# A change to a kernel

A Trainium2 kernel in raw Bass. Each change is traced through the code before it is run; then its result is given, and at the end why.

## The inputs

From the reference program:

~~~python
D_MODEL = 1024
BATCH = 1
SEQ = 1024
DEPTH = 1
DEC_BATCH = 8
DEC_SEQ = 1
PAST_LEN = 4096
PAGE_SIZE = 128
N_META = 16
SSD_HEADS = 8
SSD_HEAD_DIM = 64
SSD_WIDTH = SSD_HEADS * SSD_HEAD_DIM
SSD_GROUPS = 2
D_STATE = 64
CONV_W = 4
CONV_DIM = SSD_WIDTH + 2 * SSD_GROUPS * D_STATE
SSD_CHUNK = 128
MLA_HEADS = 8
QK_NOPE = 64
QK_ROPE = 32
QK_DIM = QK_NOPE + QK_ROPE
V_DIM = 64
MLA_WIDTH = MLA_HEADS * V_DIM
Q_LORA = 384
KV_LORA = 256
ROPE_THETA = 10000.0
Q_BLOCK = 128
ATTN_SCALE = QK_DIM ** -0.5
D_FF = -(-8 * D_MODEL // (3 * 256)) * 256
EPS = 1e-6
IN_COLS = SSD_WIDTH + CONV_DIM + SSD_HEADS + Q_LORA + KV_LORA + QK_ROPE
IN_SPLITS = (SSD_WIDTH, SSD_WIDTH + CONV_DIM, SSD_WIDTH + CONV_DIM + SSD_HEADS,
             SSD_WIDTH + CONV_DIM + SSD_HEADS + Q_LORA, IN_COLS - QK_ROPE)
kernel_name = 'hybrid_ssd_mla_meta_decoder_step'
~~~

The reference program's inputs, by name, type and shape:

~~~text
x_prompt: float32 [1, 1024, 1024]
x_sample: float32 [8, 1, 1024]
cache_kv_latent: float32 [1, 320, 128, 256]
cache_k_rope: float32 [1, 320, 128, 32]
state_conv: float32 [1, 8, 3, 768]
state_ssm: float32 [1, 8, 8, 64, 64]
page_table: int32 [8, 32]
meta_tokens: float32 [16, 1024]
attn_norm_g: float32 [1, 1024]
w_in: float32 [1, 1024, 1960]
conv_w: float32 [1, 4, 768]
conv_b: float32 [1, 768]
dt_bias: float32 [1, 8]
a_log: float32 [1, 8]
d_skip: float32 [1, 8]
ssd_norm_g: float32 [1, 512]
q_norm_g: float32 [1, 384]
w_uq: float32 [1, 384, 768]
kv_norm_g: float32 [1, 256]
w_ukv: float32 [1, 256, 1024]
q_head_g_nope: float32 [1, 64]
q_head_g_rope: float32 [1, 16]
k_head_g_nope: float32 [1, 64]
k_head_g_rope: float32 [1, 16]
mla_out_g: float32 [1, 512]
w_out: float32 [1, 1024, 1024]
ffn_norm_g: float32 [1, 1024]
w_gate: float32 [1, 1024, 2816]
w_up: float32 [1, 1024, 2816]
w_down: float32 [1, 2816, 1024]
~~~

## The kernel

This version passes the check below. Parts that the changes do not touch are left out, as marked.

~~~python
import math
from collections import namedtuple
from contextlib import ExitStack
import concourse.bass as bass
from concourse import mybir
F32 = mybir.dt.float32
F32R = mybir.dt.float32r
I32 = mybir.dt.int32
ALU = mybir.AluOpType
ACT = mybir.ActivationFunctionType
AXX = mybir.AxisListType.X
RMAX = bass.bass_isa.ReduceOp.max
# ... lines 13 to 154 left out
    S = {n: sem(n) for n in names}
# ... lines 156 to 991 left out
        def split_product(dst, hi, lo, w_hi, w_lo, name, before=None):
# ... lines 993 to 1703 left out
        self.S = {n: sem(n) for n in names}
# ... lines 1705 to 1756 left out
        S, ps, ssq, sraw, rs, steps = self.S, self.ps, self.ssq[p], self.sraw[p], self.rs, self.dve_steps
# ... lines 1758 to 1797 left out
        S, steps, row = self.S, self.dve_steps, lambda i: self.mg[:, i, :]
# ... lines 1799 to 1879 left out
    S, pool_steps, dve_steps = d.S, d.pool_steps, d.dve_steps
# ... lines 1881 to 2275 left out
    S = {x: sem(f"{x}_then_{THEN[x][0]}" if x in THEN else x) for x in names}
# ... lines 2277 to 2451 left out
            if i == 2:
                dve.wait_ge(d.stored, 32)
                keep_norms(0)
            keep_norms(i - 1)
            if i < LAST:
                residual(i)
    @block.tensor
    def _(pe):
        def turn_ssd(i):
            R = rows(i)
            rows_loaded(pe, i)
            after(pe, "mv0_ready", i)
            for k in range(4):
                ins = pe.transpose(ps[:, 0, k * P:k * P + R], ys[i % 2][0:R, k * P:(k + 1) * P], ident[0:R, 0:R])
            out(ins, "ysT_ready")
        def turn_att(i):
            R = rows(i)
            pe.wait_ge(S["at_normed"], i + 1)
            after(pe, "mv1_ready", i)
            for k in range(4):
                ins = pe.transpose(ps[:, 1, k * P:k * P + R], at[i % 2][0:R, k * P:(k + 1) * P], ident[0:R, 0:R])
            out(ins, "atT_ready")
        def turn_norms(i):
            R = rows(i)
            pe.wait_ge(S["n_ready"], i + 1)
            for j, name in enumerate(("nTa", "nTb")):
                after(pe, name + "_copied", i)
                for k in range(4):
                    ins = pe.transpose(ps[:, 6 + j, k * P:k * P + R], n[i % 2][0:R, (4 * j + k) * P:(4 * j + k + 1) * P],
                                       ident[0:R, 0:R])
                out(ins, name + "_ready")
        def between(i, k):
            if i == 0 and k == 6:
                d.max_turned(pe, NS - 1)
            if i == 1 and k == 0:
                d.max_spread(pe, NS - 1)
            if i == 1 and k == 3:
                d.weigh(pe, NS - 1, 1)
            if i == 1 and k == 5:
                d.gather_output(pe, NS - 1)
            if i == 1 and k == 7:
                d.up(pe)
            if k == (4 if i == 0 else 2) and i < LAST:
                turn_ssd(i + 1)
                turn_att(i + 1)
            if i == 2 and k == 4:
                pe.wait_ge(d.S["att_done"], 1)
                turn_norms(0)
            if i == 2 and k == 6 or i > 2 and k == 4:
                turn_norms(i - 1)
        def project(i):
            R = rows(i)
            after(pe, "h_done", i - 1)
            for k in range(KM):
                between(i, k)
                if k % 4 == 0:
                    pe.wait_ge(S["mix_lo_done"], i * 2 + k // 4 + 1)
                if i == 0:
                    weights.wait_low(pe, k)
                for c in range(2):
                    cols = slice(c * 512, (c + 1) * 512)
                    for m, w in ((mix_hi, weights.hi), (mix_hi, weights.lo), (mix_lo, weights.hi)):
                        ins = pe.matmul(ps[0:R, 2 + 2 * (i % 2) + c, :], m[i % 2][:, k, 0:R], w[:, k, cols],
                                        start=(k == 0 and w is weights.hi and m is mix_hi),
                                        stop=(k == KM - 1 and m is mix_lo))
            out(ins, "o_ready")
        turn_ssd(0)
        d.scores_back(pe, NS - 1, NG - 1)
        turn_att(0)
        for i in range(NT + 1):
            project(i)
    ctx.close()
    for i in range(2):
        S[f"x_loaded{i}"], S[f"rows_loaded{i}"] = x_loaded[i], weights.rows_loaded[i]
    return Earlier(S, pool_steps, dve_steps)
def ffn_block(nc, a, s, ps, h, nT_hi, nT_lo, up, regions, earlier):
    ctx = ExitStack()
    sem = lambda name: ctx.enter_context(nc.semaphore("f_" + name))
    KF = FF // P
    PARTS = KF // 2
# ... lines 2532 to 2538 stand in the diff
    m_base = h_base + 4 * (NT + 1) * D
    turned = [Arena(nc, regions.w_lo.base, 8 * HK * HC), Arena(nc, regions.w_hi.base, 8 * HK * (HC + NS))]
    after_turned = turned[1].base + 4 * turned[1].size
    small = Arena(nc, after_turned, (up.halves.base - P - after_turned) // 4)
    at_h0 = Arena(nc, h_base, D)
    s_area = [Arena(nc, h_base + 4 * 5 * D, 4 * D), Arena(nc, h_base + 4 * D, 4 * D)]
    a_area = [up.halves, Arena(nc, m_base, 4 * KD * P)]
    rest = Arena(nc, m_base + 16 * KD * P, (regions.top - m_base) // 4 - 4 * KD * P)
    t_hi, t_lo, t_raw = [], [], []
    for p in range(2):
        view = turned[p].views()
        t_hi.append([view(f"f_t_hi{p}{t}", [P, HK, HC + NS * p], F32R) for t in range(4)])
        t_lo.append([view(f"f_t_lo{p}{t}", [P, HK, HC + NS * p], F32R) for t in range(4)])
        view = turned[p].views(4 * HK * (HC + NS * p))
        t_raw.append([view(f"f_t_raw{p}{t}", [P, HK, HC + NS * p]) for t in range(4)])
    a_hi, a_lo, s_hi, s_lo, s_raw = [up.hi], [up.lo], [], [], []
    a_raw = [a_area[q].views(2 * KD * P)(f"f_a_raw{q}", [P, 2, KD, P]) for q in range(2)]
    view = a_area[1].views()
    a_hi.append(view("f_a_hi1", [P, 2, KD, P], F32R))
    a_lo.append(view("f_a_lo1", [P, 2, KD, P], F32R))
    for q in range(2):
        view = s_area[q].views()
        s_hi.append(view(f"f_s_hi{q}", [P, 4, HK, P], F32R))
        s_lo.append(view(f"f_s_lo{q}", [P, 4, HK, P], F32R))
        s_raw.append(s_area[q].views(4 * HK * P)(f"f_s_raw{q}", [P, 4, HK, P]))
    view = small.views()
    s1, s2 = [[view(f"f_{n}{q}", [P, HC + NS]) for q in range(2)] for n in ("s1", "s2")]
    s3, c22 = view("f_s3", [P, HC + NS]), view("f_c22", [P, HC + NS])
    hid_s, sum_s = [view(f"f_hid_s{q}", [P, 2, CG]) for q in range(2)], view("f_sum_s", [P, 2, NS])
    acc_s = small.views()("f_acc_s", [P, 512])
    view, last = at_h0.views(), rest.views()
    ea = [view(f"f_ea{q}", [P, HC]) for q in range(2)]
    eb = [view("f_eb0", [P, HC + NS]), last("f_eb1", [P, HC + NS])]
    view = s_area[0].views()
    st_s = rest.views(HC + NS)("f_st_s", [NS, 2])
    n_s, nv_s = view("f_n_s", [NS, D]), view("f_nv_s", [P, KD, NS])
    hid_areas = Arena(nc, up.halves.base - P, up.halves.size + P // 4), Arena(nc, m_base, (regions.top - m_base) // 4)
    hid_raw = [hid_areas[q].views()(f"f_hid_raw{q}", [P, 2, COLS]) for q in range(2)]
    view = hid_areas[0].views()
    hid_lo, hid_hi = [view("f_hid_lo0", [P, 2, COLS], F32R)], [view("f_hid_hi0", [P, 2, COLS], F32R)]
    view = hid_areas[1].views()
    hid_lo.append(view("f_hid_lo1", [P, 2, COLS], F32R))
    hid_hi.append(view("f_hid_hi1", [P, 2, COLS], F32R))
    view = s_area[0].views()
    wd_raw, wd_hi = view("f_wd_raw", [P, 2, D]), [view("f_wd_hi0", [P, 2, D], F32R)]
    wd_lo = [regions.w_lo.views()("f_wd_lo0", [P, 2, D], F32R)]
    view = regions.w_hi.views()
    wd_hi.append(view("f_wd_hi1", [P, 2, D], F32R))
    wd_lo.append(view("f_wd_lo1", [P, 2, D], F32R))
    y = regions.n_hi.views()("f_y", [P, NT, D])
    h_again = regions.n_lo.views()("f_h_again", [P, NT, D])
    hs_again = at_h0.views()("f_hs_again", [NS, D])
    names = """s_by_dve s_squared s_rstd s_turned w_sums p1_ready p2_ready p3_ready p4_ready p5_ready p6_ready p7_ready
    s1_done taken tanh_a tanh_b hid_a hid_b down_ready added""".split()
    S = {x: sem(x) for x in names}
    FROM = {}
    for first, (then, count) in THEN.items():
        S[then], FROM[then] = earlier.S[first], count
    S["w_hi_done"], S["w_lo_done"] = up.hi_done, up.lo_done
    FROM["w_hi_done"] = FROM["w_lo_done"] = 2
    w_loaded = [sem(f"w_loaded{j}") for j in range(2)]
    hs_stored, hs_loaded, y_stored = sem("hs_stored"), sem("hs_loaded"), sem("y_stored")
    hid_stored = [sem(f"hid_stored{q}") for q in range(2)]
    pool_steps, dve_steps = earlier.pool_steps, earlier.dve_steps
    block = ctx.enter_context(nc.Block())
    T1, T3, T2, T4 = range(4)
    T_MADE = {T1: 3, T3: 3, T2: 5, T4: 7}
    P1, P6, P7, P5, P2, P4, P3 = range(7)
    GL, UL, GR, UR = range(4)
    T_READ = {T1: 4, T3: 5, T2: 6, T4: 7}
    def out(ins, name):
        ins.then_inc(S[name], 1)
    def wait(eng, name, n):
        eng.wait_ge(S[name], FROM.get(name, 0) + n)
    def after(eng, name, n):
        if n > 0:
            wait(eng, name, n)
    def direct(u):
        return u in DIRECT
    def nth(u):
        return sum(direct(v) == direct(u) for v in range(u))
# ... lines 2620 to 2623 left out
        before = sum(2 if direct(v) else 6 for v in range(u))
# ... lines 2625 to 2756 left out
    def _(act):
# ... lines 2758 to 2822 left out
        high_turned(0, T1)
        high_turned(0, T3)
        tanh_left(0)
        tanh_right(0)
        high_turned(0, T2)
        high_turned(0, T4)
# ... lines 2829 to 2835 left out
        for t in (T1, T3, T2, T4):
# ... lines 2837 to 2854 left out
    def _(dve):
# ... lines 2856 to 2859 left out
        def turn_sums(p, steps):
# ... lines 2861 to 2864 left out
            whole, extra = t_raw[p][T3][:, :, :], slice(HC, HC + NS)
            tt = lambda o, x, z, op: dve.tensor_tensor(out=o, in0=x, in1=z, op=op)
            for n in steps:
                if n == 1:
                    if p == 1:
                        tt(t_raw[1][T1][:, :, extra], hi(lo_k, slice(SEQ, COLS)), lo(lo_k, slice(SEQ, COLS)), ADD)
                    tt(t[T1], hi(lo_k, right), hi(lo_k, left), SUB)
                    ins = tt(whole, hi(hi_k, wide), hi(lo_k, wide), SUB)
                if n == 2:
                    tt(t[T1], t[T1], lo(lo_k, right), ADD)
                    ins = tt(whole, whole, lo(hi_k, wide), ADD)
                if n == 3:
                    tt(t[T1], t[T1], lo(lo_k, left), SUB)
                    ins = tt(whole, whole, lo(lo_k, wide), SUB)
                if n == 4:
                    ins = tt(t[T2], hi(hi_k, right), t[T1], SUB)
                if n == 5:
                    if p == 1:
                        dve.tensor_scalar(t_raw[1][T2][:, :, extra], t_raw[1][T3][:, :, extra], 1.0, None, ALU.mult)
                    ins = tt(t[T2], t[T2], lo(hi_k, right), ADD)
                if n == 6:
                    ins = tt(t[T4], hi(hi_k, left), t[T2], SUB)
                    if p == 1:
                        dve.memset(t_raw[1][T4][:, :, extra], 0.0)
                if n == 7:
                    ins = tt(t[T4], t[T4], lo(hi_k, left), ADD)
# ... lines 2891 to 2928 left out
            wait(dve, "p7_ready", nth(u) + 1)
            wait(dve, "taken", taken(u, P6))
            take(dve.tensor_tensor(out=s3[:, 0:n], in0=ps[:, bank(u, P7), 0:n], in1=s2[q][:, 0:n], op=ADD))
            wait(dve, "p5_ready", nth(u) + 1)
            wait(dve, "taken", taken(u, P7))
            dve.tensor_tensor(out=c22[:, 0:n], in0=ps[:, bank(u, P5), 0:n], in1=s3[:, 0:n], op=ADD)
            take(dve.tensor_tensor(out=s2[q][:, 0:n], in0=ps[:, bank(u, P5), 0:n], in1=s2[q][:, 0:n], op=ADD))
        def left(u):
            q = slot(u)
            wait(dve, "p2_ready", nth(u) + 1)
            take(dve.tensor_tensor(out=s1[q][:, 0:HC], in0=ps[:, bank(u, P2), 0:HC], in1=s1[q][:, 0:HC], op=ADD))
            wait(dve, "p4_ready", nth(u) + 1)
            wait(dve, "taken", taken(u, P5))
            take(dve.tensor_tensor(out=s3[:, 0:HC], in0=ps[:, bank(u, P4), 0:HC], in1=s3[:, 0:HC], op=ADD))
            wait(dve, "tanh_a", u + 1)
            dve_steps(dve, dve.scalar_tensor_tensor(out=ea[q][:, :], in0=ea[q][:, :], scalar=1.0, in1=s1[q][:, 0:HC],
                                                    op0=ADD, op1=ALU.mult))
            wait(dve, "taken", taken(u, P4))
            out(dve.scalar_tensor_tensor(out=ea[q][:, :], in0=ea[q][:, :], scalar=0.5, in1=s3[:, 0:HC],
                                         op0=ALU.mult, op1=ALU.mult), "hid_a")
        def right(u):
            q, n = slot(u), width(u)
            wait(dve, "p3_ready", nth(u) + 1)
            wait(dve, "taken", taken(u, P5))
            take(dve.tensor_tensor(out=s2[q][:, 0:n], in0=ps[:, bank(u, P3), 0:n], in1=s2[q][:, 0:n], op=ADD))
        def finish_right(u):
            q, n = slot(u), width(u)
            wait(dve, "tanh_b", u + 1)
            wait(dve, "taken", taken(u, P3))
            dve_steps(dve, dve.scalar_tensor_tensor(out=eb[q][:, 0:n], in0=eb[q][:, 0:n], scalar=1.0, in1=s2[q][:, 0:n],
                                                    op0=ADD, op1=ALU.mult))
            out(dve.scalar_tensor_tensor(out=eb[q][:, 0:n], in0=eb[q][:, 0:n], scalar=0.5, in1=c22[:, 0:n],
                                         op0=ALU.mult, op1=ALU.mult), "hid_b")
        def low_down(i):
            q = i % 2
            wait(dve, "hid_hi_done", 2 * i + 2)
            wait(dve, "hid_s_done", i + 1)
            out(dve.tensor_tensor(out=hid_lo[q][:, 1, :], in0=hid_raw[q][:, 1, :], in1=f32(hid_hi[q][:, 1, :]), op=SUB), "down_lo_dve")
            wait(dve, "p4_ready", nth(UNITS - 2) + 1)
            wait(dve, "wd_hi_done", 2 * i + 2)
            out(dve.tensor_tensor(out=wd_lo[q][:, 1, :], in0=wd_raw[:, 1, :], in1=f32(wd_hi[q][:, 1, :]), op=SUB), "down_lo_dve")
        def add(i, t):
            n, at = i * NT + t, down_bank(i * NT + t)
            rows_ = y[:, t, :].rearrange("p (c n) -> p c n", c=2)
            wait(dve, "down_ready", n + 1)
            if i == 0:
                out(dve.tensor_scalar(rows_, ps[:, at:at + 2, :], 1.0, None, ALU.mult), "added")
                return
            if i == 6 + t // 2:
                wait(dve, "h_loaded", 16 * 4)
                dve_steps(dve, dve.tensor_tensor(out=y[:, t, :], in0=h_again[:, t, :], in1=y[:, t, :], op=ADD))
            out(dve.tensor_tensor(out=rows_, in0=ps[:, at:at + 2, :], in1=rows_, op=ADD), "added")
        rows_ = h[0:NS, 0, :].rearrange("p (c n) -> p c n", c=2)
        out(dve.tensor_tensor(out=rows_, in0=ps[0:NS, 2:4, :], in1=rows_, op=ADD), "s_by_dve")
        turn_sums(0, (1, 2, 3))
        wait(dve, "s_rstd", 1)
        out(dve.tensor_scalar(n_s[:, :], h[0:NS, 0, :], st_s[:, 1:2], None, ALU.mult), "s_by_dve")
        turn_sums(0, (4, 5))
        wait(dve, "s_turned", 1)
        out(dve.tensor_tensor(out=nv_s[:, :, :], in0=ps[:, 3, 0:KD * NS].rearrange("p (k r) -> p k r", k=KD),
                              in1=bc(regions.ffn_g[:, :], NS, 2), op=ALU.mult), "s_by_dve")
        wait(dve, "s_by_dve", 3)
        dve_steps(dve, dve.tensor_scalar(nT_hi[:, :, SEQ:SEQ + NS], nv_s[:, :, :], 1.0, None, ALU.mult))
        out(dve.tensor_tensor(out=nT_lo[:, :, SEQ:SEQ + NS], in0=nv_s[:, :, :], in1=f32(nT_hi[:, :, SEQ:SEQ + NS]), op=SUB), "s_by_dve")
        turn_sums(0, (6, 7))
        products(0)
        for t, n in ((T1, 1), (T3, 2), (T2, 3), (T4, 4)):
            low_turned(0, t, n)
        products(1)
        weight_sums(2)
        wait(dve, "s_by_dve", 4)
        dve.wait_ge(up.lo_done, 2)
        turn_sums(1, (1, 2))
        products(2)
        turn_sums(1, (3,))
        products(3)
        turn_sums(1, (4, 5, 6, 7))
        wait(dve, "consts", 1)
        for u in range(4, UNITS):
            if direct(u):
# ... lines 3009 to 3015 stand in the diff
                if not direct(u - 1):
                    finish_right(u - 1)
                third_sum(u)
                if u == UNITS - 1:
                    low_down(0)
                left(u)
                right(u)
            if u % 2 == 0 and u // 2 + 1 < KF:
                weight_sums(u // 2 + 1)
        finish_right(UNITS - 1)
        for i in range(PARTS):
            if i == PARTS - 1:
                wait(dve, "sample_down", PARTS)
                out(dve.tensor_scalar(acc_s[:, :], ps[:, 2, :], 1.0, None, ALU.mult), "acc_done")
            for t in range(NT):
                add(i, t)
                if t == 5 and i + 1 < PARTS:
                    low_down(i + 1)
                if i == PARTS - 1 and t == 2:
                    wait(dve, "sample_ready", 1)
                    dve.wait_ge(hs_loaded, 16)
                    rows_ = hs_again[:, :].rearrange("p (c n) -> p c n", c=2)
                    out(dve.tensor_tensor(out=rows_, in0=ps[0:NS, 2:4, :], in1=rows_, op=ADD), "sample_done")
    @block.tensor
    def _(pe):
        def reuse(u, j):
            n = places.index((u, j))
            if n >= 8:
                wait(pe, *freed(*places[n - 8]))
        def rows_split(u, j):
            f = u // 2
            if f == 0:
                pe.wait_ge(up.lo_done, j + 1)
            elif f == 1:
                wait(pe, "w_lo_done", 1 + j)
            else:
                wait(pe, "w_lo_done", split_before(f) + (1, 4)[j])
        def group(u, at):
            q, j, cols = (u // 2) % 2, at % 2, halves(u % 2)[0 if at < GR else 2]
            n = HC if at < GR else width(u)
            rows_split(u, j)
            reuse(u, at)
            for k in range(KD):
                for m, (w, x) in enumerate(((a_hi, nT_hi), (a_hi, nT_lo), (a_lo, nT_hi))):
                    ins = pe.matmul(ps[:, bank(u, at), 0:n], w[q][:, j, k, :], x[:, k, cols],
                                    start=(k == 0 and m == 0), stop=(k == KD - 1 and m == 2))
            out(ins, ("gate_ready", "up_ready")[j])
        def turn_samples():
            wait(pe, "s_by_dve", 2)
            for k in range(KD):
                ins = pe.transpose(ps[:, 3, k * NS:(k + 1) * NS], n_s[:, k * P:(k + 1) * P], regions.ident[0:NS, 0:NS])
            out(ins, "s_turned")
        def product(name, at, n, w_hi, w_lo, x_hi, x_lo):
            for k in range(HK):
                for j, (w, x) in enumerate(((w_hi, x_hi), (w_hi, x_lo), (w_lo, x_hi))):
                    ins = pe.matmul(ps[:, at, 0:n], w(k), x(k), start=(k == 0 and j == 0), stop=(k == HK - 1 and j == 2))
            out(ins, name)
        def weight(u, j, d):
            q = (u // 2) % 2
            return (lambda k: a_hi[q][:, j, HK * d + k, :]), (lambda k: a_lo[q][:, j, HK * d + k, :])
        def weight_sum(u, j):
            q = (u // 2) % 2
            return (lambda k: s_hi[q][:, j, k, :]), (lambda k: s_lo[q][:, j, k, :])
        def block_of(u, d, c):
            cols = halves(u % 2)[c]
            return (lambda k: nT_hi[:, HK * d + k, cols]), (lambda k: nT_lo[:, HK * d + k, cols])
        def turned_sum(u, t, n):
            p = u % 2
            return (lambda k: t_hi[p][t][:, k, 0:n]), (lambda k: t_lo[p][t][:, k, 0:n])
        def weights_split(u, n):
            if u % 2 == 0:
                wait(pe, "w_lo_done", split_before(u // 2) + n)
        def turned_split(u, n):
            if u in FIRST:
                wait(pe, "t_lo_dve", 4 * (u % 2) + n)
        def p1(u):
            weights_split(u, 1)
            reuse(u, P1)
            product("p1_ready", bank(u, P1), HC, *weight(u, 0, 0), *block_of(u, 0, 0))
        def p6(u):
# ... lines 3096 to 3098 left out
            product("p6_ready", bank(u, P6), width(u), *weight_sum(u, 1), *turned_sum(u, T2, width(u)))
        def p7(u):
            weights_split(u, 3)
            reuse(u, P7)
            product("p7_ready", bank(u, P7), width(u), *weight_sum(u, 2), *turned_sum(u, T3, width(u)))
        def p5(u):
            reuse(u, P5)
            product("p5_ready", bank(u, P5), width(u), *weight_sum(u, 0), *turned_sum(u, T1, width(u)))
# ... lines 3107 to 3109 left out
        def p4(u):
# ... lines 3111 to 3113 left out
            product("p4_ready", bank(u, P4), HC, *weight(u, 1, 1), *turned_sum(u, T4, HC))
# ... lines 3115 to 3236 left out
~~~

## The check

Each version is built for the chip and then run in the instruction-level simulator with its race detector on. The run must end, and the outputs must be finite and agree with the reference within bounds. A version can fail by a data race, a semaphore race, a deadlock, NaN or inf, wrong values, a read of memory that it has not written, or a refusal by the build. The simulator fills memory that was never written with NaN and refuses most reads of bytes that still belong to an earlier tile. The race detector takes semaphore waits and drains, with what follows from them, as order. Queue order serves between TensorE's matmuls and transposes, except in the row-tile case below; on another engine it does not order a compute instruction's write after an earlier compute instruction's read, whatever the distance. It also counts as data races, when nothing orders them, two engines on one PSUM bank and 32-partition quadrant, reads included; two matmuls from different row tiles of one tiling mode into one bank and quadrant; and two Pool instructions in which different Q7 cores both read or both write the same 16 partitions, the cores being counted from each operand's start partition. A wait on an engine's compute instruction covers its earlier compute instructions. Most reads of SBUF or PSUM bytes last written under another tensor's name are refused, padding included.

## Change 1, to the kernel above

~~~diff
--- before.py
+++ after.py
@@ -2532,7 +2532,7 @@
     COLS = SEQ + NS
     HK, HC, CG = KD // 2, SEQ // 4, 32
     UNITS = 2 * KF
-    DIRECT = (0, 1, 2, 3, 5, 7)
+    DIRECT = (0, 1, 2, 3, 5)
     FIRST = [4, 9]
     f32 = lambda t: t.bitcast(F32)
     h_base = up.halves.base + 4 * up.halves.size
@@ -3009,7 +3009,7 @@
                 if not direct(u - 1):
                     finish_right(u - 1)
                 products(u)
-                for t, n in {5: ((T1, 1), (T3, 2)), 7: ((T2, 3), (T4, 4))}[u]:
+                for t, n in ((T1, 1), (T3, 2), (T2, 3), (T4, 4)):
                     low_turned(1, t, n)
             else:
                 second_sum(u)
~~~

### Trace

1. The diff by hunk.
   - Line 2535: `DIRECT` loses 7. Unit 7 moves from four direct groups (GL, UL, GR, UR) to seven products (P1, P6, P7, P5, P2, P4, P3). This touches `nth`, `places`, `bank`, the `taken` counts, `t_hi[1]`, `t_lo[1]`, `s_hi[1]` and `s_lo[1]`. `FIRST = [4, 9]` stays.
   - Line 3012: the DVE issues all four `low_turned(1, t, n)` in unit 5, instead of two in unit 5 and two in unit 7.

2. Does the dictionary removal leave an odd trip? The DVE loop runs over u = 4..43 (FF = 2816, KF = 22, UNITS = 44). Direct units from 4 on are now only 5. At u=5 all four low parts are issued, with n = 1, 2, 3, 4. At u=7 the else branch runs `second_sum`, `finish_right(6)`, `third_sum`, `left` and `right`. The four lows are still made once and before unit 7 on the DVE, so `t_lo_dve` still totals 4 + 4 = 8.

3. Are the sums for p=1 ready by then? `turn_sums(1, (4, 5, 6, 7))` stands before the loop, so `t_raw[1]` is complete on the DVE. The ACT high parts come from `for t in (T1, T3, T2, T4):` at line 2836, whose surroundings are left out. Whether an ACT step before it waits for unit 6 or 7 is not visible. A cycle is possible only there, and no printed line shows one.

4. Counts. `nth(u)` is computed from `direct`. For old unit 9, the nondirect units before it were 4, 6, 8, giving 3; now they are 4, 6, 7, 8, giving 4. Producers and consumers both use the function. Total bank places go from 6·4 + 38·7 = 290 to 5·4 + 39·7 = 293, so the final rotation shifts by three banks. `reuse` uses `places.index` and `freed`, so it follows within the units. The hand-over to the down products lies in lines left out.

5. Who orders the PE reads of `t_hi[1]` and `t_lo[1]`? The guard is `if u in FIRST: wait(pe, "t_lo_dve", 4 * (u % 2) + n)`. Before the change, odd units 1, 3, 5 and 7 were direct, so 9 was the first odd reader and waited for 4 + n. Now 7 is the first odd reader, and 7 is not in `[4, 9]`. Its guard is empty. The wait at unit 9 comes after unit 7's reads.

6. Can another wait stand in? `weights_split(u, n)` acts only for `u % 2 == 0`, so it gives nothing at u=7. `reuse` remains. Places around there are unit 5 with four, unit 6 with seven, unit 7 with seven.
   - Unit 7 P1 is eight places after unit 5 UR.
   - Unit 7 P6 is eight after unit 6 P1.
   - Unit 7 P7 is eight after unit 6 P6.

   For unit 6 itself, P1..P5 reach back to unit 4's P5, P2, P4, P3, and P2, P4, P3 reach back to unit 5's GL, UL, GR. On the DVE, unit 5's `products(5)` precedes `low_turned(1, ...)`, so frees met by unit 5 do not cover the low writes.

7. Does unit 7 P6's reuse wait cover them? It depends on who frees unit 6 P1. `before = sum(2 if direct(v) else 6 ...)` gives six `taken` increments for seven products, and the printed takes are for P7, P5 (s2), P2, P4 and P3, with P6 waited on as `taken(u, P6)`. P1 is the one without a take, matching the separate `s1_done`, whose incrementing line is left out. If it is an ACT copy into `s1`, it needs `p1_ready` and earlier uses of the slot, none of which is shown to follow the DVE's unit 5 lows.

8. Unit 7 P7 waits on unit 6 P6's take, which the DVE issues after the lows, so from P7 on the order is recovered. P6, however, reads `turned_sum(u, T2, width(u))` first, if products run in the numbered order; the main loop is left out. `p7` and `p5` print no `turned_split`, which agrees with P6 being the guarded first reader. So `t_lo[1][T2]`, written by the DVE in unit 5, is read by PE at unit 7 P6 with no printed order.

9. Would the simulator meet unwritten bytes instead? The DVE lows are issued right after unit 5's products, while PE still has unit 6's seven products to stream, so the bytes are probably written in time. The missing order remains for the detector. Unit 9's guard is merely redundant now.

10. Weighing: the strongest fault is the stale `FIRST`, leaving P6 of unit 7 without a wait for the turned low parts. It hinges on the hidden freeing of P1. Less likely are a cycle through ACT's placement of the p=1 high parts and a bank hand-over fixed to 290 places. The forecast is a data race on `t_lo[1][T2]`.

Verdict before the run: it fails with a data race (chance of passing: 13 in 100).

### Result

The version failed with a data race.

~~~text
RaceCondition: Single-core race (core 0)
READ(f_t_lo12_19172) without proper synchronization with prior op WRITE(f_t_lo12_19172) which is DVE instruction #1593, but this READ is only synchronized with DVE instructions through #1590.
Prior Instruction I-20767 : DVE TensorTensor wait:S[m_mv0_ready_then_t_hi_done]>=16 out=[dt.float32r@f_t_lo12_19172_set:[[1056, 128], [1, 1056]]] in=[dt.float32@f_t_raw12_19176_set:[[1056, 128], [1, 1056]], dt.float32@f_t_hi12_19168_set:[[1056, 128], [1, 1056]]] op=AluOpType.subtract  update:S[m_mix_hi_done_then_t_lo_dve]++1
Current Instruction I-22998 :  PE Matmult out=[dt.float32@sm_ps_set+3584:[[4096, 128], [1, 264]]] in=[dt.float32r@f_t_lo12_19172_set:[[1056, 128], [1, 264]], dt.float32r@f_s_hi1_19185_set+512:[[2048, 128], [1, 128]]] start_tensor_calc=False stop_tensor_calc=False tile_size=(128, 128) tile_position=(0, 0) 
~~~

## Trying a fix

Steps 5 and 8 found it. Writer #1593 is the DVE subtract into `t_lo[1][T2]`; the PE matmul, reading `s_hi[1]` at +512 (`weight_sum(u, 1)`), is `p6(7)`, synchronized only through #1590. `FIRST` must name 7, the first odd product unit, so that the existing guard fires there.

~~~diff
--- before.py
+++ after.py
@@ -2534,5 +2534,5 @@
     UNITS = 2 * KF
     DIRECT = (0, 1, 2, 3, 5)
-    FIRST = [4, 9]
+    FIRST = [4, 7]
     f32 = lambda t: t.bitcast(F32)
     h_base = up.halves.base + 4 * up.halves.size
~~~

With 7 in `FIRST`, the guard waits for `t_lo_dve` at 4 + n before the unit's products. The DVE makes those four increments in unit 5, ahead of anything of its own that needs unit 7's products, so no cycle shows. Unit 9 follows on the PE and inherits the order. What remains is a left-out line that assumes unit 7 is direct, such as a reuse wait on the weight sums or the hand-over to the down banks; that is the smaller risk. Chance of passing: 80 in 100.

The patched version passed the check.

The run confirms that the wait at unit 7 removes the race and that no second fault shows; the patched version was not run on a chip. The patch cures the fault and keeps the change whole. The forecast's "before the unit's products" is too wide: `p1`, `p7` and `p5` print no `turned_split`. That `p6` has one rests on left-out lines, and the pass bears it out.

## Why change 1 failed

A read on one engine of what another wrote needs a wait that covers the write, as the message and the code show. In the starting kernel unit 7 was direct, so unit 9 was the first odd reader, and its place in `FIRST` gave the wait.

The Trainium skill's architecture page says that engines synchronise only through semaphores and calls unsynced concurrent access to the same memory a real hazard. A chip could therefore read stale low parts. That was not run.

The trace in hindsight. Step 5 decided it by finding the guard empty at unit 7, and step 8 named the buffer and the reader.

The counts of 290 and 293 places, `nth(9)` going from 3 to 4, 44 units, and 4 + 4 `t_lo_dve` increments all hold.

Steps 6 to 8 rested on lines left out: `places`, `freed`, the first lines of `p6` and the `s1_done` increment. The message settles the main doubt, whether freeing the bank of unit 6's `P1` orders the read: it does not. The two side doubts, a cycle through ACT (step 3) and the bank hand-over at 293 places (step 4), are not faults under the check, since the patched version keeps the same `DIRECT` and passes.

To carry over. When a change moves a unit from one code path to another, find the new first reader of each shared buffer and check that a wait orders it after the write. Where the wait comes from a hand-written list of guarded units, such as `FIRST`, check that the list names it.
